# A change to a kernel

A Trainium2 kernel in Tile. Each change is traced through the code before it is run; then its result is given, and at the end why.

## The inputs

From the reference program:

~~~python
D_MODEL = 2048
BATCH = 1
SEQ = 256
DEPTH = 1
CTX_LEN = 256
GRID_W = 64
MIX_W = 2 * D_MODEL
SSD_W = MIX_W // 2
SSD_HEADS = 32
SSD_HEAD_DIM = SSD_W // SSD_HEADS
SSD_GROUPS = 8
SSD_STATE = 128
SSD_CHUNK = 128
CONV_W = 5
MLP_W = MIX_W - SSD_W
MLP_GROUPS = 16
MLP_GROUP_DIM = MLP_W // MLP_GROUPS
MLP_CHUNK = 128
GN = SSD_GROUPS * SSD_STATE
XBC_W = SSD_W + 2 * GN
DT_W = 2 * SSD_HEADS
IN_W = XBC_W + DT_W + SSD_W + 3 * MLP_W
EPS = 1e-6
kernel_name = "hybrid_ssd_chunkmlp_prefix_dit"
_drawn_inputs = setup_inputs
def setup_inputs(seed: int = 0) -> dict:
    key = jax.random.key(seed)
    ks = jax.random.split(key, 20)
    D = D_MODEL
    nrm = jax.random.normal
    x = nrm(ks[0], (BATCH, SEQ, D), jnp.float32)
    c = nrm(ks[1], (BATCH, D), jnp.float32)
    ctx = nrm(ks[2], (BATCH, CTX_LEN, D), jnp.float32)
    c_ctx = nrm(ks[3], (D,), jnp.float32)
    w_ada = nrm(ks[4], (DEPTH, D, 3 * D), jnp.float32) * (0.5 * D ** -0.5)
    b_ada = 0.01 * nrm(ks[5], (DEPTH, 3 * D), jnp.float32)
    g_pre = 1.0 + 0.05 * nrm(ks[6], (DEPTH, D), jnp.float32)
    g_post = 1.0 + 0.05 * nrm(ks[7], (DEPTH, D), jnp.float32)
    w_in = nrm(ks[8], (DEPTH, D, IN_W), jnp.float32) * D ** -0.5
    conv_w = nrm(ks[9], (DEPTH, CONV_W, XBC_W), jnp.float32) * CONV_W ** -0.5
    conv_b = 0.01 * nrm(ks[10], (DEPTH, XBC_W), jnp.float32)
    u_dt = jax.random.uniform(ks[11], (DEPTH, 2, SSD_HEADS), jnp.float32)
    dt0 = jnp.exp(u_dt * (np.log(0.1) - np.log(0.001)) + np.log(0.001))
    dt_bias = dt0 + jnp.log(-jnp.expm1(-dt0))
    a_log = jnp.log(jax.random.uniform(ks[12], (DEPTH, 2, SSD_HEADS), jnp.float32, 1.0, 16.0))
    d_skip = 1.0 + 0.1 * nrm(ks[13], (DEPTH, SSD_HEADS), jnp.float32)
    g_ssd = 1.0 + 0.05 * nrm(ks[14], (DEPTH, SSD_W), jnp.float32)
    g_v = 1.0 + 0.05 * nrm(ks[15], (DEPTH, MLP_W), jnp.float32)
    w_s = nrm(ks[16], (DEPTH, MLP_GROUPS, MLP_CHUNK, MLP_CHUNK), jnp.float32) * (0.5 * MLP_CHUNK ** -0.5)
    b_s = 1.0 + 0.05 * nrm(ks[17], (DEPTH, MLP_GROUPS, MLP_CHUNK), jnp.float32)
    g_mlp = 1.0 + 0.05 * nrm(ks[18], (DEPTH, MLP_W), jnp.float32)
    w_out = nrm(ks[19], (DEPTH, MIX_W, D), jnp.float32) * MIX_W ** -0.5
    return {"x": x, "c": c, "ctx": ctx, "c_ctx": c_ctx, "w_ada": w_ada, "b_ada": b_ada,
            "g_pre": g_pre, "g_post": g_post, "w_in": w_in, "conv_w": conv_w, "conv_b": conv_b,
            "dt_bias": dt_bias, "a_log": a_log, "d_skip": d_skip, "g_ssd": g_ssd, "g_v": g_v,
            "w_s": w_s, "b_s": b_s, "g_mlp": g_mlp, "w_out": w_out}
def setup_inputs(seed=0):
    import zlib
    import numpy as np
    out = dict(_drawn_inputs(seed))
    spreads = {}
    factors = {'ctx': 5.583,
     'c_ctx': 5.269,
     'b_ada': 4.933,
     'g_post': 3.74,
     'conv_b': 8.0,
     'd_skip': 5.914,
     'g_ssd': 5.385,
     'g_v': 8.0,
     'b_s': 6.198,
     'g_mlp': 5.461}
    for name, (base, spread) in spreads.items():
        noise = np.random.default_rng([zlib.crc32(name.encode()), seed]).standard_normal(out[name].shape)
        drawn = base * np.exp(spread * noise) if base else spread * noise
        out[name] = __import__('jax').numpy.asarray(drawn.astype(out[name].dtype))
    for name, factor in factors.items():
        out[name] = (out[name] * factor).astype(out[name].dtype)
    return out
~~~

## The kernel

This version passes the check below. Parts that the changes do not touch are left out, as marked.

~~~python
from contextlib import ExitStack
import concourse.bass as bass
import concourse.tile as tile
from concourse import mybir
from concourse.masks import make_identity
from concourse._compat import with_exitstack
F32 = mybir.dt.float32
F32R = mybir.dt.float32r
BF16 = mybir.dt.bfloat16
AF = mybir.ActivationFunctionType
ALU = mybir.AluOpType
PSUM = bass.MemoryType.PSUM
P = 128
D = 2048
KT = D // P
TOK = 512
EPS = 1e-6
NGRP = 8
FIRST = (0, 1, 2, 3, 12, 13, 15)
REST = tuple(i for i in range(28) if i not in FIRST) + (30, 28, 29, 31)
NST = len(FIRST)
WST = 64 + NST * P
WH = 64 + 3 * P
NSING = 4
KD = 12
XROW = ((6, 7, 8, 9), (10, 11, 12, 13, 14), (), (), (), (), (), (15,))
LAST = (-1, 4, 5, 0, 1, 2, 3, 6)
WSSD = (0, 1, 2, 3, 4, 12, 5, 6, 13, 7, 8, 14, 9, 10, 15, 11)
C_BADA, C_GPRE, C_GSSD, C_GMLP, C_BS, C_CW, C_CB, C_GPOST, NPC = 0, 48, 64, 80, 96, 112, 272, 304, 320
def _tile_order():
    order = []
    for g in range(NGRP):
        order += [2 * g, 2 * g + 1, 16 + g, 24 + g]
    return order
# ... lines 35 to 53 left out
):
    nc = tc.nc
    ORDER = _tile_order()
    def mkpool(**kw):
        return tc.tile_pool(reuse_waits="tile", **kw)
# ... lines 59 to 61 left out
    def load_raw(src, name):
        raw = wp["raw"].tile([P, 2048], F32, tag="raw", name=name)
        nc.sync.dma_start(raw, src)
        return raw
    def split(raw, n, name):
        hi = wp["spl"].tile([P, n], F32R, tag="hi", name=f"hi_{name}")
        lo = wp["spl"].tile([P, n], F32R, tag="lo", name=f"lo_{name}")
        nc.scalar.copy(hi, raw)
        nc.vector.tensor_tensor(lo, raw, hi.bitcast(F32), op=ALU.subtract)
        return hi, lo
    ypad = ctx.enter_context(mkpool(name="ypad", bufs=1, side="right"))
    ypad.tile([P, 120], F32, name="ypad")
    ypool = ctx.enter_context(mkpool(name="ypool", bufs=1, side="right"))
    y = ypool.tile([P, 4, 2, 512], F32, tag="big16", name="y")
# ... lines 76 to 82 left out
    pc = cpool.tile([P, NPC], F32, name="pc")
    nc.scalar.dma_start(pc[:, 0:C_GSSD], pcols[:, 0:C_GSSD])
    ident = cpool.tile([P, P], F32, name="ident")
    make_identity(nc, ident)
    ones = cpool.tile([P, P], F32, name="ones")
    nc.vector.memset(ones, 1.0)
    def tri(pool, name, sgn, strict):
        t = pool.tile([P, P], F32, name=name)
        nc.gpsimd.memset(t, 1.0)
        nc.gpsimd.affine_select(
            out=t, in_=t, pattern=[[sgn, P]], compare_op=ALU.is_gt if strict else ALU.is_ge,
            fill=0.0, base=0, channel_multiplier=-sgn,
        )
        return t
# ... lines 97 to 100 left out
    dsk = cpool.tile([P, 32], F32, name="dsk")
    hab = stp.tile([P, KT, 2, 2], F32, name="hab")
    bab = stp.tile([P, KT, 2], F32, name="bab")
    nc.vector.tensor_scalar(bab[:, :, 0], pc[:, C_BADA + 16 : C_BADA + 32], 1.0, None, op0=ALU.add)
    nc.vector.tensor_copy(bab[:, :, 1], pc[:, C_BADA : C_BADA + 16])
    gate = cpool.tile([P, 32], F32, name="gate")
    nc.gpsimd.memset(gate, 0.0)
    cpool.tile([P, 64], F32, name="cpad")
    hhi = [hpool.tile([P, TOK], F32R, name=f"hhi{k}") for k in range(KT)]
    hlo = [hpool.tile([P, TOK], F32R, name=f"hlo{k}") for k in range(KT)]
    def mm3(ps, whi, wlo, k, start, stop, lat_only=False):
        s = slice(256, 512) if lat_only else slice(0, 512)
        nc.tensor.matmul(ps, lhsT=whi, rhs=hhi[k][:, s], start=start, stop=False)
        nc.tensor.matmul(ps, lhsT=whi, rhs=hlo[k][:, s], start=False, stop=False)
        nc.tensor.matmul(ps, lhsT=wlo, rhs=hhi[k][:, s], start=False, stop=stop)
    def bc(ap, axis, n):
        u = ap.unsqueeze(axis)
        shp = list(u.shape)
        shp[axis] = n
        return u.to_broadcast(shp)
    def yseg(j):
        return y[:, j % 4, j // 4]
# ... lines 123 to 125 left out
    slot = (1, 2, 0, 3)
# ... lines 127 to 129 left out
    at = yseg(0)[:, 256:512].rearrange("p (t h) -> p t h", t=4)
# ... lines 131 to 134 left out
    def spt(shape, name):
        return sps.tile(shape, F32, tag="s", name=name)
    xT = stx.tile([P, KT, TOK], F32, name="xT")
    epsc = stp.tile([P, 1], F32, name="epsc")
    nc.vector.memset(epsc, EPS)
    sc = stp.tile([P, KT, 32], F32, name="sc")
    nc.vector.memset(sc, 0.0)
    sc2 = stp.tile([P, KT, 2], F32, name="sc2")
    nc.sync.dma_start(sc2, ccols)
    sqr = st3.tile([P, WST], F32, tag="wst", name="sqr")[:, 0:512], stp.tile([P, 512], F32, name="sqf")
    cb, cbj = (yseg(2), yseg(3)), yseg(0)
    part = {}
    sel = stp.tile([P, 4, 32], F32, name="sel")
# ... lines 148 to 150 left out
    UNITS = [(kt,) for kt in range(NSING)] + [(m, m + 1) for m in range(NSING, KT, 2)]
    def ada_place(ci):
        if ci < 2 * NSING:
            return ci // 2, 64, 8 * (ci % 2), 8
        return (ci - 2 * NSING) // 4 + NSING, 128, 4 * (ci % 4 - 1), 4
    def ada_load(*cs):
        for ci in cs:
            if ci >= 2 * NSING and ci % 4 == 3:
                ada_load2(ci)
            else:
                ada_raw[ci] = load_raw(wada[ci], f"ada_{ci}")
    ada_ps = {}
    def ada_rows(c):
        u, k0 = c // 2, 8 * (c % 2)
        if k0 == 0:
            ada_ps[u] = spt([P, 512], f"psada{u}")
        ps = ada_ps[u]
        raw = ada_raw.pop(c)
        for kk in range(8):
            g = kk % 4
            nc.tensor.matmul(ps[32 * g : 32 * g + 32, 0:256], lhsT=sc[:, k0 + kk, :], rhs=raw[:, kk * 256 : (kk + 1) * 256],
                             start=k0 == 0 and kk < 4, stop=k0 > 0 and kk >= 4)
    def ada_keep(u):
        cp = st2.tile([P, 256], F32, tag="cp", name=f"adac{u}")
        nc.vector.tensor_copy(cp, ada_ps[u][:, 0:256])
        ada_ps[u] = cp, ada_ps[u][:, 256:260]
    def ada_sum(u):
        cp, pt = ada_ps[u]
        for q in range(2):
            nc.tensor.matmul(pt[:, 2 * q : 2 * q + 2], lhsT=cp[:, q * P : (q + 1) * P], rhs=sel[:, 0, 0:2],
                             start=True, stop=True)
    def ada_one(u):
        pt = ada_ps.pop(u)[1]
        for q in range(2):
            nc.scalar.activation(hab[:, u, q, :], pt[:, 2 * q : 2 * q + 2], AF.Identity, bias=bab[:, u, q : q + 1])
    def ada_mm(ci):
        u, n, k0, nk = ada_place(ci)
        if k0 == 0:
            ada_ps[u] = spt([P, 512], f"psada{u}")
        ps = ada_ps[u]
        raw = ada_raw.pop(ci)
        for kk in range(nk):
            k = k0 + kk
            for g in range(4):
                o = (kk * 4 + g) * n
                nc.tensor.matmul(ps[32 * g : 32 * g + 32, 0:n], lhsT=sc[:, k, :], rhs=raw[:, o : o + n],
                                 start=k == 0, stop=k == (KT if u < NSING else KD) - 1)
    def ada_part(u, i):
        q, v = divmod(i, 2)
        if i == 0:
            part[u] = ada_raw.pop(4 * u - 2 * NSING), st2.tile([P, 4, 2], F32, tag="part", name=f"part{u}")
        raw, acc = part[u]
        nc.vector.scalar_tensor_tensor(cbj, raw[:, q * 512 : (q + 1) * 512], 1.0, cb[v], op0=ALU.mult, op1=ALU.mult,
                                       accum_out=acc[:, q, v : v + 1])
    def ada_bias(u):
        acc = part[u][1]
        m = UNITS[u][0]
        if u == len(UNITS) - 1:
            nc.vector.memset(pc[:, C_GSSD : C_GSSD + 1], 0.0)
            nc.vector.memset(dsk[:, 0:1], 0.0)
        nc.vector.tensor_tensor(acc, acc, bc(bab[:, m : m + 2].rearrange("p k q -> p (k q)"), 2, 2), op=ALU.add)
    def ada_fin(u):
        ps = ada_ps.pop(u)
        n = 64 * len(UNITS[u])
        tr = st2.tile([P, 128], F32, tag="row", name=f"adat{u}")
        nc.vector.transpose(tr[:, 0:n], ps[:, 0:n])
        m = UNITS[u][0]
        b = part.pop(u)[1] if u in part else bc(bab[:, m], 2, 2)
        nc.vector.tensor_tensor(hab[:, m : m + n // 64].rearrange("p k q v -> p (k q) v"),
                                tr[:, 0:n].rearrange("p (q r) -> p q r", r=32)[:, :, 0:2], b, op=ALU.add)
    ET = mybir.EngineType
# ... lines 222 to 224 left out
    def wst_load(kt):
        w = st3.tile([P, WST], F32, tag="wst", name=f"wst{kt}")
        nc.sync.dma_start(w, wst[kt])
        wraw[kt] = w
# ... lines 229 to 231 left out
    def ada_load2(c):
        ada_raw[c] = raw = wp["raw"].tile([P, 2048], F32, tag="raw", name=f"ada_{c}")
        for hf in range(2):
            nc.sync.dma_start(raw[:, hf * 1024 : (hf + 1) * 1024], wada[c][:, hf * 1024 : (hf + 1) * 1024])
    ada_load2(1)
    wraw[0] = st3.tile([P, WST], F32, tag="wst", name="wst0")
# ... lines 238 to 246 left out
    def warm(*ns):
        for n in ns:
            nc.tensor.matmul(psw[:, 0:n], lhsT=ones, rhs=ones[:, 0:1].to_broadcast([P, n]), start=True, stop=True)
    warm(512, 512, 512)
    pcv = [acp.tile([P, 512], F32, tag="acc", name=f"pscb{v}") for v in range(2)]
# ... lines 252 to 276 left out
    rc = stp.tile([P, KT], F32, name="rc")
# ... lines 278 to 286 left out
    for i in range(6):
        psx.append(spt([P, 512], f"psx{i}") if i < 4 else acp.tile([P, 512], F32, tag="acc", name=f"psx{i}"))
# ... lines 289 to 291 left out
    def split_hi(kt, a=0, b=WST):
        if a == 0:
            sp0[kt] = (wp["spl"].tile([P, WST + 64], F32R, tag="hi", name=f"hi_st{kt}"),
                       wp["spl"].tile([P, WST - 64], F32R, tag="lo", name=f"lo_st{kt}"))
        nc.scalar.copy(sp0[kt][0][:, 64 + a : 64 + b], wraw[kt][:, a:b])
    def split_dt(kt):
        hi = sp0[kt][0]
        nc.vector.tensor_tensor(hi[:, 0:64], wraw[kt][:, 0:64], hi[:, 64:P].bitcast(F32), op=ALU.subtract)
    def split_lo(kt, a=64, b=WST):
        hi, lo = sp0[kt]
        nc.vector.tensor_tensor(lo[:, a - 64 : b - 64], wraw[kt][:, a:b], hi[:, 64 + a : 64 + b].bitcast(F32), op=ALU.subtract)
    def scale_x(kt):
        nc.vector.scalar_tensor_tensor(xT[:, kt, :], xT[:, kt, :], pc[:, C_GPRE + kt : C_GPRE + kt + 1], rb,
                                       op0=ALU.mult, op1=ALU.mult)
    def make_h(kt, i):
        t = (hhi[kt], xT[:, kt, :])[i]
        for v, s in enumerate((slice(256, 512), slice(0, 256))):
            nc.scalar.activation(t[:, s], xT[:, kt, s], AF.Identity, bias=hab[:, kt, 1, v : v + 1],
                                 scale=hab[:, kt, 0, v : v + 1])
    def make_hs(kt, i):
        a, b = hab[:, kt, 0], hab[:, kt, 1]
        t = (hhi[kt], xT[:, kt, :])[i]
        nc.scalar.activation(t[:, 256:512], xT[:, kt, 256:512], AF.Identity, bias=b[:, 0:1], scale=a[:, 0:1])
        nc.vector.tensor_scalar(t[:, 0:256], xT[:, kt, 0:256], a[:, 1:2], b[:, 1:2], op0=ALU.mult, op1=ALU.add)
    def make_hl(kt):
        nc.vector.tensor_tensor(hlo[kt], xT[:, kt, :], hhi[kt].bitcast(F32), op=ALU.subtract)
    def dt_tok():
        nc.scalar.copy(zdt, psdt)
        ps = spt([P, 4, 64], "pstok")
        for t in range(4):
            nc.tensor.matmul(ps[:, slot[t], :], lhsT=zdt[:, t * P : (t + 1) * P], rhs=fold, start=True, stop=True)
        nc.vector.tensor_tensor(zt.rearrange("p (t h) -> p t h", t=4), ps, bc(dtc, 1, 4), op=ALU.add)
# ... lines 324 to 356 left out
    STEPS = {"a": ada_mm, "f": ada_fin, "v": lambda ui: ada_part(*ui), "b": ada_bias, "r": ada_rows, "x": scale_x, "e": make_hl, "s": lambda ni: make_hs(*ni), "k": ada_keep, "g": ada_sum, "o": ada_one,
             "h": lambda ni: make_h(*ni), "c": split_hi, "c1": lambda n: split_hi(n, 0, WH), "c2": lambda n: split_hi(n, WH), "d": split_dt, "l": split_lo,
             "l1": lambda n: split_lo(n, 64, WH), "l2": lambda n: split_lo(n, WH)}
    def dt_mm(kt, low):
        nc.tensor.matmul(psdt, lhsT=sp0[kt][0][:, 0:P], rhs=(hhi, hlo)[low][kt], start=kt == 0 and not low,
                         stop=kt == KT - 1 and bool(low))
# ... lines 363 to 419 left out
    cv1 = cvs.enter_context(mkpool(name="cv1", bufs=1))
# ... lines 421 to 428 left out
    def load_to(n):
        while pos[0] < min(n, len(stream)):
            raws[pos[0]] = load_raw(stream[pos[0]], f"w{pos[0]}")
            pos[0] += 1
    def raw_half(u):
        load_to(u // 2 + 3)
        return raws[u // 2][:, (u % 2) * 1024 : (u % 2 + 1) * 1024]
    def split_hi(u):
        raw = raw_half(u)
        hi = wp["spl"].tile([P, 1024], F32R, tag="hi", name=f"hi_w{u}")
        nc.scalar.copy(hi, raw)
        halves[u] = (hi, None)
    def split_lo(u):
        hi = halves[u][0]
        lo = wp["spl"].tile([P, 1024], F32R, tag="lo", name=f"lo_w{u}")
        nc.vector.tensor_tensor(lo, raw_half(u), hi.bitcast(F32), op=ALU.subtract)
        halves[u] = (hi, lo)
    def split_to(n):
        while pos[1] < min(n, 2 * len(stream)):
            u = pos[1]
            raw = raw_half(u)
            if u in hold:
                for q in range(2):
                    rq, t = raw[:, q * 512 : (q + 1) * 512], hold[u] + q
                    nc.scalar.copy(hhi[t], rq)
                    nc.vector.tensor_tensor(hlo[t], rq, hhi[t].bitcast(F32), op=ALU.subtract)
            else:
                halves[u] = split(raw, 1024, f"w{u}")
            pos[1] += 1
    def half(u):
        if pos[1]:
            split_to(u + 4)
        else:
            later(0.1, lambda: split_hi(u + 3))
            later(1.4, lambda: split_lo(u + 3))
        return halves.pop(u)
    queue = []
    now = [0.0]
    seq = [0]
    def later(dt, fn):
        queue.append((now[0] + dt, seq[0], fn))
        seq[0] += 1
    def pump(dt=0.0, flush=False):
        now[0] += dt
        while True:
            due = [q for q in queue if flush or q[0] <= now[0]]
            if not due:
                return
            q = min(due)
            queue.remove(q)
            q[2]()
    done = {}
    def conv_tile(i, src, d0, ds):
        ch = ORDER[i]
        lat = ch >= 24
        n = 256 if lat else 512
        cw = pc[:, C_CW + 5 * i : C_CW + 5 * i + 5]
        l0 = 0 if lat else 256
        T = {}
        def tap0():
            if ch < 16:
                o = cv3.tile([P, n], F32, tag="xs", name=f"xbc{i}")
            else:
                o = cv2.tile([P, n], F32, tag="cs" if lat else "bs", name=f"xbc{i}")
            nc.scalar.activation(o, src, AF.Identity, bias=pc[:, C_CB + i : C_CB + i + 1], scale=cw[:, 2:3])
            T["o"] = o
        def taps():
            o = T["o"]
            o4 = o[:, l0 : l0 + 256].rearrange("p (r t) -> p r t", r=4)
            src4 = src[:, l0 : l0 + 256].rearrange("p (r t) -> p r t", r=4)
            for k in (0, 1, 3, 4):
                s = k - 2
                parts = [(o4, src4, 64)]
                if not lat:
                    parts.append((o[:, 0:256], src[:, 0:256], 256))
                for (a, z, w) in parts:
                    o0, o1 = max(0, -s), w - max(0, s)
                    ao = a[..., o0:o1]
                    zi = z[..., o0 + s : o1 + s]
                    nc.vector.scalar_tensor_tensor(ao, zi, cw[:, k : k + 1], ao, op0=ALU.mult, op1=ALU.add)
        def silu():
            nc.scalar.activation(T["o"], T["o"], AF.Silu)
            done[i] = T["o"]
        later(d0, tap0)
        later(d0 + 0.9, taps)
        later(d0 + ds, silu)
    dtt = cv1.tile([P, 4, 64], F32, name="dtt")
    ed = cv1.tile([P, 384], F32, name="ed")
    acol = yseg(7)[:, 384:512].rearrange("p (a h) -> p a h", a=4)
    arow = yseg(6)[0:32].rearrange("p (a q) -> p a q", a=4)
    acs = drp.tile([2, 32, 2 * P], F32, name="acs")
    eu = ed.rearrange("p (u h) -> p u h", h=32)
    def wctx(t, d):
        return eu[:, 4 + t if d == 0 else t]
    def wlt(d):
        return eu[:, 3 - d]
    eac = ed[:, 192:320].rearrange("p (c d h) -> p c d h", c=2, d=2)
    eat = ed[:, 320:384].rearrange("p (d h) -> p d h", d=2)
    def dt_all():
        nc.scalar.activation(A, A, AF.Exp)
        nc.vector.scalar_tensor_tensor(e, zt, -1.0, zt, op0=ALU.mult, op1=ALU.min)
        split_hi(0)
        nc.scalar.activation(e, e, AF.Exp)
        split_lo(0)
        split_hi(1)
        nc.vector.tensor_scalar(s1, e, 2.0, None, op0=ALU.add)
        nc.vector.reciprocal(s1, s1)
        split_hi(2)
        nc.vector.tensor_tensor(s1, s1, e, op=ALU.mult)
        nc.vector.tensor_tensor(s2, s1, s1, op=ALU.mult)
        nc.vector.tensor_scalar(pl, s2, 2.0 / 15.0, None, op0=ALU.mult)
        split_lo(1)
        for m in (13, 11, 9, 7, 5, 3):
            nc.vector.scalar_tensor_tensor(pl, pl, 2.0 / m, s2, op0=ALU.add, op1=ALU.mult)
        nc.vector.scalar_tensor_tensor(pl, pl, 2.0, s1, op0=ALU.add, op1=ALU.mult)
        nc.vector.scalar_tensor_tensor(dtt.rearrange("p t h -> p (t h)"), zt, 0.0, pl, op0=ALU.max, op1=ALU.add)
        nc.vector.scalar_tensor_tensor(at, dtt, -1.0, bc(A, 1, 4), op0=ALU.mult, op1=ALU.mult)
        split_lo(2)
    def dt_decay():
        psd = spt([P, 384], "psd")
        pu = psd.rearrange("p (u h) -> p u h", h=32)
        a8 = at.rearrange("p t (d h) -> p (t d) h", d=2)
        terms = [
            (tri_lt, slice(0, 3), slice(3, 8, 2)),
            (tri_gt, slice(3, 6), slice(0, 5, 2)),
            (ones, slice(1, 5, 3), slice(3, 5)),
            (tri_le, slice(6, 9, 2), slice(0, 7, 6)),
            (tri_ge, slice(7, 10, 2), slice(1, 8, 6)),
            (ones, slice(10, 12), slice(0, 8, 7)),
        ]
        for n, (m, dst, src) in enumerate(terms):
            nc.tensor.matmul(pu[:, dst, :], lhsT=m, rhs=a8[:, src, :], start=n == 0, stop=n == len(terms) - 1)
        nc.scalar.activation(ed, psd, AF.Exp)
    def dt_weights():
        d8 = dtt.rearrange("p t (d h) -> p (t d) h", d=2)
        nc.vector.tensor_tensor(eu[:, 0:3], eu[:, 0:3], d8[:, 3:8:2], op=ALU.mult)
        nc.vector.tensor_tensor(eu[:, 3:6], eu[:, 3:6], d8[:, 0:5:2], op=ALU.mult)
    def dt_rows():
        psa = spt([32, 4, P], "psa")
        for d in range(2):
            for c in range(2):
                nc.tensor.matmul(psa[:, d * 2 + c, :], lhsT=at[:, 3 * c, d * 32 : (d + 1) * 32],
                                 rhs=tri_le if d == 0 else tri_ge, start=True, stop=True)
        nc.scalar.copy(arow, psa)
    def dt_out():
        for d in range(2):
            nc.gpsimd.dma_start(acs[d], arow[:, 2 * d : 2 * d + 2].rearrange("h c q -> h (c q)"))
        row_load(0, 1)
        row_load(0, 0)
    def dt_cols():
        pst = spt([P, 4, 32], "pst")
        for a in range(4):
            nc.tensor.transpose(pst[:, a, :], arow[:, a, :], ident[0:32, 0:32])
        nc.scalar.mul(acol, pst, -1.0)
    rows_ = {}
    def row_load(g, d):
        if g >= NGRP:
            return
        R = cv1.tile([P, 4, 2, P], F32, tag=f"R{d}", name=f"R{d}_{g}")
        nc.gpsimd.dma_start(R.rearrange("p h c q -> p (h c q)"),
                            acs[d, 4 * g : 4 * g + 4, :].rearrange("h x -> (h x)").unsqueeze(0).partition_broadcast(P))
        rows_[g, d] = R
    gs_ = {}
    def hp(ap):
        return ap.rearrange("p (h q) -> p h q", h=4)
    def by_pe(g, what):
        return what != "x0" if g == 0 else g == NGRP - 1 and what in ("x1", "y")
    def by_parts(g):
        return g > 0
    def sc_parts(g):
        return 0 < g < NGRP - 1
    def turn(T, src, nm):
        nc.vector.transpose(T.rearrange("p (b g c) -> p g b c", b=4, g=4), src.rearrange("p (g b c) -> p g b c", g=4, b=4))
        D = drt.tile([64, 1024], F32, tag="D", name=f"D{nm}")
        nc.sync.dma_start(D.rearrange("(b g a) (i c) -> (a i) (b g) c", b=4, g=4, c=32),
                            T.rearrange("p (u c) -> p u c", c=32))
        return D
    def turned(dst, D):
        for b in range(4):
            nc.sync.dma_start(dst[32 * b : 32 * b + 32].rearrange("p (u c) -> p u c", c=32),
                                D[16 * b : 16 * b + 16, :].rearrange("u (i c) -> i u c", c=32))
    def ssd_x(g, xi):
        S = gs_.setdefault(g, {})
        if xi == 0:
            S["xk"] = cv2.tile([P, 2, 4, P], F32, tag="xk", name=f"xk{g}")
        xt = done.pop(4 * g + xi)
        if not by_pe(g, f"x{xi}"):
            T = cv2.tile([P, 512], F32, tag="tt", name=f"tx{g}{xi}")
            S["Dx", xi] = turn(T, xt, f"x{g}{xi}")
            return
        p = spt([P, 4, P], f"ptx{g}{xi}")
        for t in range(4):
            nc.tensor.transpose(p[:, t, :], xt[:, t * P : (t + 1) * P], ident)
        S["ptx", xi] = p
    def ssd_xc(g, xi):
        xk = gs_[g]["xk"][:, xi]
        if by_pe(g, f"x{xi}"):
            nc.scalar.copy(xk, gs_[g]["ptx", xi])
        else:
            turned(xk.rearrange("p t c -> p (t c)"), gs_[g]["Dx", xi])
    def xtok_(g, t):
        return gs_[g]["xk"][:, :, t].rearrange("p x (h q) -> p x h q", h=2)
    def hx(ap):
        return ap.rearrange("p (x h q) -> p x h q", x=2, h=2)
    def hb(ap):
        return bc(ap.rearrange("p (x h) -> p x h", x=2), 3, 64)
    def ssd_w(g, t=None):
        S = gs_[g]
        h4 = slice(4 * g, 4 * g + 4)
        if t is None:
            S["xw"] = xw = cv1.tile([P, 2, 2, 256], F32, tag="hp", name=f"xw{g}")
        for tt in range(2) if t is None else (t,):
            if t is not None:
                S["xr", t] = cv2.tile([P, 2, 256], F32, tag="tt", name=f"xr{g}{t}")
            for d in range(2):
                o = xw[:, tt, d, :] if t is None else S["xr", t][:, d]
                nc.gpsimd.tensor_tensor(hx(o), xtok_(g, tt), hb(wctx(tt, d)[:, h4]), op=ALU.mult)
    def hi_lo(hi, lo, raw):
        nc.scalar.copy(hi, raw)
        nc.vector.tensor_tensor(lo, raw, hi.bitcast(F32), op=ALU.subtract)
    def pair4(g, nm):
        return [cv1.tile([P, 2, 2, 256], F32R, tag=f"{w}p", name=f"{nm}{w}{g}") for w in "hl"]
    def ssd_wp(g, t):
        S = gs_[g]
        if t == 0:
            S["xp"] = pair4(g, "xw")
        hi_lo(S["xp"][0][:, t], S["xp"][1][:, t], S["xr", t])
    def ssd_bp(g):
        S = gs_[g]
        bp = S["bp"] = cv1.tile([P, 2, 2, P], F32R, tag="yo1", name=f"bp{g}")
        hi_lo(bp[:, 0], bp[:, 1], S["bk"][:, 0:2])
    def ssd_cp(g):
        S = gs_[g]
        cp = S["cp"] = cv1.tile([P, 2, 256], F32R, tag="xl", name=f"cp{g}")
        hi_lo(cp[:, 0], cp[:, 1], done[4 * g + 3])
    def ssd_hp(g):
        S = gs_[g]
        S["hp"] = pair4(g, "hs")
        hi_lo(*S["hp"], S["hs"])
    def ssd_wl(g):
        h4 = slice(4 * g, 4 * g + 4)
        xl = cv1.tile([P, 2, 256], F32, tag="xl", name=f"xl{g}")
        for d in range(2):
            nc.gpsimd.tensor_tensor(hx(xl[:, d, :]), xtok_(g, 2 + d), hb(wlt(d)[:, h4]), op=ALU.mult)
        gs_[g]["xl"] = xl
    def ssd_b(g):
        bt = done[4 * g + 2]
        S = gs_.setdefault(g, {})
        S["bk"] = cv1.tile([P, 4, P], F32, tag="bk", name=f"bk{g}")
        if not by_pe(g, "b"):
            T = cv2.tile([P, 512], F32, tag="tt", name=f"tb{g}")
            S["Db"] = turn(T, bt, f"b{g}")
            return
        p = spt([P, 4, P], f"ptb{g}")
        for t in range(4):
            nc.tensor.transpose(p[:, t, :], bt[:, t * P : (t + 1) * P], ident)
        S["ptb"] = p
    def ssd_bc(g):
        bk = gs_[g]["bk"]
        if by_pe(g, "b"):
            nc.scalar.copy(bk, gs_[g]["ptb"])
        else:
            turned(bk.rearrange("p t c -> p (t c)"), gs_[g]["Db"])
    def ssd_d(g, d, c, h2):
        R = rows_[g, d]
        for h in (h2, h2 + 1):
            nc.scalar.activation(R[:, h, c, :], R[:, h, c, :], AF.Identity,
                                 bias=acol[:, 2 * d + c, 4 * g + h : 4 * g + h + 1])
    def ssd_min(g, c):
        R = rows_[g, 0]
        gs_.setdefault(g, {})["E"] = R
        nc.vector.tensor_tensor(R[:, :, c, :], R[:, :, c, :], rows_[g, 1][:, :, c, :], op=ALU.min)
        if c == 1:
            later(LATER_B.get(g, 0), lambda: row_load(g + 1, 1))
    def ssd_e(g):
        E = gs_[g]["E"]
        nc.scalar.activation(E, E, AF.Exp)
    LATER_B = {}
    def plan_d(d0, g, step, d):
        if g < NGRP:
            for n in range(4):
                later(d0 + n * step, lambda n=n: ssd_d(g, d, n // 2, 2 * (n % 2)))
    def plan_e(d0, g):
        if g < NGRP:
            later(d0, lambda: ssd_min(g, 0))
            later(d0 + 0.7, lambda: ssd_min(g, 1))
            later(d0 + 2, lambda: ssd_e(g))
    def ssd_cb(g):
        S = gs_[g]
        bt, ct = done[4 * g + 2], done[4 * g + 3]
        pcb = spt([P, 2, P], f"pcb{g}")
        for c in range(2):
            nc.tensor.matmul(pcb[:, c, :], lhsT=bt[:, 256 + c * P : 384 + c * P], rhs=ct[:, c * P : (c + 1) * P],
                             start=True, stop=True)
        S["pcb"] = pcb
    def ssd_cbm(g):
        S = gs_[g]
        cbf = cv1.tile([P, 2, P], F32, tag="cbf", name=f"cbf{g}")
        cbb = cv1.tile([P, 2, P], F32, tag="cbb", name=f"cbb{g}")
        nc.vector.tensor_tensor(cbb, S["pcb"], bc(tri_ge, 1, 2), op=ALU.mult)
        nc.vector.tensor_tensor(cbf, S["pcb"], bc(tri_le, 1, 2), op=ALU.mult)
        S["cbf"], S["cbb"] = cbf, cbb
    def ssd_states(g):
        S = gs_[g]
        bk, xl = S["bk"], S["xl"]
        psc = spt([P, 2, 256], f"psc{g}")
        for t in range(2):
            if sc_parts(g):
                bh, bl = (S["bp"][:, i, t] for i in range(2))
                xh, xo = (p[:, t] for p in S["xp"])
                nc.tensor.matmul(psc, lhsT=bh, rhs=xh, start=t == 0, stop=False)
                nc.tensor.matmul(psc, lhsT=bh, rhs=xo, start=False, stop=False)
                nc.tensor.matmul(psc, lhsT=bl, rhs=xh, start=False, stop=t == 1)
            else:
                nc.tensor.matmul(psc, lhsT=bk[:, t, :], rhs=S["xw"][:, t], start=t == 0, stop=t == 1)
        psl = spt([P, 2, 256], f"psl{g}")
        for d in range(2):
            nc.tensor.matmul(psl[:, d, :], lhsT=bk[:, 2 + d, :], rhs=xl[:, d, :], start=True, stop=True)
        S["psc"], S["psl"] = psc, psl
    def ssd_hc(g):
        S = gs_[g]
        S["hs"] = cv1.tile([P, 2, 2, 256], F32, tag="hs", name=f"hs{g}")
        nc.scalar.copy(S["hs"].rearrange("p c d x -> p (c d) x")[:, 0:4:3, :], S["psc"])
    def ssd_hd(g):
        hs, h4 = gs_[g]["hs"], slice(4 * g, 4 * g + 4)
        for d in range(2):
            c = 1 - d
            nc.gpsimd.tensor_tensor(hp(hs[:, c, d, :]), hp(hs[:, 1 - c, d, :]), bc(eat[:, d, h4], 2, 64), op=ALU.mult)
    def ssd_hl(g):
        S = gs_[g]
        for d in range(2):
            hd = S["hs"][:, 1 - d, d, :]
            nc.vector.tensor_tensor(hd, S["psl"][:, d, :], hd, op=ALU.add)
    def ssd_mb(g, c):
        S = gs_[g]
        M = cv1.tile([P, 4, P], F32, tag="M", name=f"M{g}{c}")
        nc.gpsimd.tensor_tensor(M, bc(S["cbb"][:, c, :], 1, 4),
                                bc(dtt[:, 3 * c, 32 + 4 * g : 36 + 4 * g], 2, P), op=ALU.mult)
        S["M"] = M
    def ssd_m(g, c):
        S = gs_[g]
        E, M = S["E"], S["M"]
        for h in range(4):
            nc.vector.scalar_tensor_tensor(M[:, h, :], S["cbf"][:, c, :], dtt[:, 3 * c, 4 * g + h : 4 * g + h + 1],
                                           M[:, h, :], op0=ALU.mult, op1=ALU.add)
        nc.vector.tensor_tensor(E[:, :, c, :], M, E[:, :, c, :], op=ALU.mult)
    def yg(g, c):
        return y[:, g // 2, c, (g % 2) * 256 : (g % 2 + 1) * 256]
    def ssd_sk(g):
        for c in range(2):
            nc.gpsimd.tensor_tensor(hx(yg(g, c)), xtok_(g, 2 + c), hb(dsk[:, 4 * g : 4 * g + 4]), op=ALU.mult)
    def ssd_o(g):
        S = gs_[g]
        ct, hs = done[4 * g + 3], S["hs"]
        S["pso"] = [spt([P, 2, 256], f"pso{g}{c}") for c in range(2)]
        for c in range(2):
            p, cs = S["pso"][c], slice(c * P, (c + 1) * P)
            if by_parts(g):
                ch, cl = (S["cp"][:, i, cs] for i in range(2))
                hh, hl = (q[:, c] for q in S["hp"])
                nc.tensor.matmul(p, lhsT=ch, rhs=hh, start=True, stop=False)
                nc.tensor.matmul(p, lhsT=ch, rhs=hl, start=False, stop=False)
                nc.tensor.matmul(p, lhsT=cl, rhs=hh, start=False, stop=True)
            else:
                nc.tensor.matmul(p, lhsT=ct[:, cs], rhs=hs[:, c], start=True, stop=True)
    def ssd_yo(g, c):
        S = gs_[g]
        h4 = slice(4 * g, 4 * g + 4)
        yo = cv1.tile([P, 2, 256], F32, tag=f"yo{c}", name=f"yo{g}{c}")
        nc.vector.tensor_tensor(yo.rearrange("p d (h q) -> p d h q", h=4),
                                S["pso"][c].rearrange("p d (h q) -> p d h q", h=4),
                                bc(eac[:, c, :, h4], 3, 64), op=ALU.mult)
        S["yo", c] = yo
    def ssd_ya(g, c):
        yo = gs_[g]["yo", c]
        for d in range(2):
            nc.gpsimd.tensor_tensor(yg(g, c), yg(g, c), yo[:, d, :], op=ALU.add)
    def ssd_yd(g):
        S = gs_[g]
        E, xk = S["E"], S["xk"]
        ps = spt([P, 2, 2, P], f"psy{g}")
        for c in range(2):
            for q in range(2):
                for hh in range(2):
                    h = 2 * q + hh
                    nc.tensor.matmul(ps[64 * hh : 64 * hh + 64, c, q, :], lhsT=xk[:, q, 2 + c, hh * 64 : (hh + 1) * 64],
                                     rhs=E[:, h, c, :], start=True, stop=True)
        S["psy"] = ps
    def ssd_yc(g):
        S = gs_[g]
        S["yc"] = cv1.tile([P, 2, 2, P], F32, tag="M", name=f"yc{g}")
        if by_pe(g, "y"):
            nc.scalar.copy(S["yc"], S["psy"])
        else:
            S["Dy"] = turn(S["yc"].rearrange("p c q k -> p (c q k)"), S["psy"].rearrange("p c q k -> p (c q k)"), f"y{g}")
    def ssd_yt(g):
        S = gs_[g]
        if not by_pe(g, "y"):
            S["pty"] = cv1.tile([P, 2, 2, P], F32, tag="yo0", name=f"yz{g}")
            turned(S["pty"].rearrange("p c q k -> p (c q k)"), S["Dy"])
            return
        S["pty"] = spt([P, 2, 2, P], f"pty{g}")
        for c in range(2):
            for q in range(2):
                nc.tensor.transpose(S["pty"][:, c, q, :], S["yc"][:, c, q, :], ident)
    def ssd_yf(g):
        ya = y[:, g // 2, :, (g % 2) * 256 : (g % 2 + 1) * 256]
        nc.vector.tensor_tensor(ya, ya, gs_[g]["pty"].rearrange("p c q k -> p c (q k)"), op=ALU.add)
    LAND = 4.5
    def plan_tile(i, src, d0=0.0, ds=5.2, tx=7.0, tw=1.5, late=0.0, td=0.0):
        g, r = divmod(i, 4)
        conv_tile(i, src, d0, ds)
        lx, lb, ly = (0.7 if by_pe(g, w) else LAND for w in (f"x{r}", "b", "y"))
        if lx == LAND:
            tw = max(tw, 2 * LAND + 3)
        if lb == LAND and g < NGRP - 1:
            late = max(late, {7: 18.0, 15: 20.0}.get(i, 14.0))
        if r < 2:
            later(d0 + tx, lambda: ssd_x(g, r))
            later(d0 + tx + lx, lambda: ssd_xc(g, r))
        if r == 1:
            late_w = lx == LAND
            if sc_parts(g):
                for t in range(2):
                    later(d0 + tx + tw + 1.3 * t, lambda t=t: ssd_w(g, t))
                    later(d0 + tx + tw + WP + 1.5 * t, lambda t=t: ssd_wp(g, t))
            else:
                later(d0 + tx + tw, lambda: ssd_w(g))
            later(d0 + tx + tw + (3 if late_w else 0) + 3 * (g == 1), lambda: ssd_wl(g))
            later(d0 + tx + tw + (6 if late_w else 3) + 3 * (g == 1), lambda: ssd_sk(g))
        if r == 2:
            later(d0 + tx, lambda: ssd_b(g))
            later(d0 + tx + lb, lambda: ssd_bc(g))
            if sc_parts(g):
                later(d0 + tx + BP, lambda: ssd_bp(g))
        if r == 3:
            d0 += late if g < NGRP - 1 else 2.0
            tp = 3.0 if by_parts(g) else 0.0
            for t, fn in [(6, ssd_cb), (6, ssd_states), (6.9, ssd_cbm), (7.6, lambda g: ssd_mb(g, 0)), (8, ssd_hc),
                          (8.7, ssd_hd), (9.4, ssd_hl), (9.5, lambda g: ssd_m(g, 0)), (11.2, lambda g: ssd_mb(g, 1)),
                          (12 + tp, ssd_o), (12.2, lambda g: ssd_m(g, 1)), (13.9 + tp, lambda g: ssd_yo(g, 0)),
                          (14.5 + tp, lambda g: ssd_yo(g, 1)), (14.7 + tp, lambda g: ssd_ya(g, 0)), (15.3 + tp, lambda g: ssd_ya(g, 1)),
                          (16 + td, ssd_yd), (16.9 + td, ssd_yc), (17.2 + td, lambda g: row_load(g + 1, 0)),
                          (16.9 + td + (1.7 if ly < 1 else LAND + 3), ssd_yt), (18.6 + td + (0.7 if ly < 1 else 2 * LAND + 6), ssd_yf)]:
                later(d0 + t, lambda fn=fn: fn(g))
            if by_parts(g):
                later(d0 + 7.2, lambda: ssd_cp(g))
                later(d0 + 10.6, lambda: ssd_hp(g))
            plan_d(d0 + 11, g + 1, 1.5, 1)
            plan_d(d0 + 24 + td, g + 1, 1.0, 0)
            plan_e(d0 + 28.5 + td, g + 1)
    WP, BP = 3.0, 14.5
    dt_all()
    later(7.5, dt_rows)
    later(8, dt_decay)
    later(8.1, dt_out)
    later(9, dt_weights)
    later(9.2, dt_cols)
    later(2.5, lambda: nc.scalar.copy(zq[2], psx[6]))
    plan_tile(0, psx[0], 5, ds=7.5, tx=9.5)
    plan_tile(1, psx[1], 12.5, ds=8.5, tx=12.3)
    plan_tile(2, psx[2], 23.5, ds=7.5, tx=11.5)
    plan_tile(3, psx[3], 29, ds=5, late=2)
    plan_d(17, 0, 1.3, 1)
    plan_d(17.6, 0, 1.3, 0)
    plan_e(22.5, 0)
    plan_tile(12, zq[0], 63, ds=7, tx=9)
    plan_tile(13, zq[1], 80, ds=7, tx=12.5)
    for n, i in enumerate(REST):
        lat = ORDER[i] >= 24
        ps = acp.tile([P, 256 if lat else 512], F32, tag="acc", name=f"psx{i}")
        for hf in range(2):
            whi, wlo = half(2 * n + hf)
            for kk in range(8):
                k = 8 * hf + kk
                w = slice(kk * P, (kk + 1) * P)
                mm3(ps, whi[:, w], wlo[:, w], k, k == 0, k == KT - 1, lat)
                if kk % 2:
                    pump(0.65 if lat else 1.3)
        if i < 8:
            plan_tile(i, ps, ds=7, tx=11.5 if i == 4 else 9, tw=12, late=10)
        else:
            plan_tile(i, ps, td=1.3 if i < 12 else 0, tx=13.0 if i == 30 else 7.0)
        if i == 14:
            plan_tile(15, zq[2], 8, late=10)
    ssq = cpool.tile([P, 3, 2, 4], F32, name="ssq")
    rr = cpool.tile([P, 3, 2], F32, name="rr")
    def rms(i):
        nc.vector.tensor_reduce(rr[:, i, :], ssq[:, i], axis=mybir.AxisListType.X, op=ALU.add)
        nc.vector.tensor_scalar(rr[:, i, :], rr[:, i, :], 1.0 / D, EPS, op0=ALU.mult, op1=ALU.add)
        nc.scalar.activation(rr[:, i, :], rr[:, i, :], AF.Sqrt)
        nc.vector.reciprocal(rr[:, i, :], rr[:, i, :])
    lt = ExitStack()
    gs = ExitStack()
    L_ = {}
    def open_lat():
        cvs.close()
        L_["big"] = ctx.enter_context(mkpool(name="big", bufs=2, side="right"))
        L_["lt2"] = lt.enter_context(mkpool(name="lt2", bufs=2))
        gsp = gs.enter_context(mkpool(name="gsp", bufs=1))
        L_["vt"] = L_["big"].tile([P, 4, 2, 512], F32, tag="b16", name="vt")
        L_["cb2"] = gsp.tile([P, D], F32, name="cb2")
        L_["junk2"] = gsp.tile([P, D], BF16, name="junk2")
        nc.gpsimd.dma_start(L_["cb2"], crow.partition_broadcast(P))
        nc.scalar.activation(L_["cb2"], L_["cb2"], AF.Silu)
    def gate_tile(j):
        raw = load_raw(wada[2 * KT + j], f"gate{j}")
        nc.vector.scalar_tensor_tensor(L_["junk2"], raw, 1.0, L_["cb2"], op0=ALU.mult, op1=ALU.mult,
                                       accum_out=gate[:, j : j + 1])
    def gate_bcast():
        gs.close()
        gp = ctx.enter_context(mkpool(name="gp", bufs=1, side="right"))
        G = gp.tile([P, D], F32, name="G")
        L_["G"] = G
        nc.vector.tensor_tensor(gate[:, 0:16], gate[:, 0:16], pc[:, C_BADA + 32 : C_BADA + 48], op=ALU.add)
        nc.vector.tensor_tensor(gate[:, 0:16], gate[:, 0:16], pc[:, C_GPOST : C_GPOST + 16], op=ALU.mult)
        gt = gp.tile([P, 32], F32, name="gt")
        nc.vector.transpose(gt, gate)
        row = drp.tile([16, P], F32, name="grow")
        for a in range(4):
            nc.gpsimd.dma_start(row[:, 32 * a : 32 * a + 32], gt[32 * a : 32 * a + 16])
        nc.gpsimd.dma_start(G, row.rearrange("j p -> (j p)").unsqueeze(0).partition_broadcast(P))
    def lat_t(kind, j4):
        src = (L_["vt"] if kind == 2 else y)[:, j4]
        T = L_["lt2"].tile([P, 1024], F32, tag="gw", name=f"T{kind}{j4}").rearrange("p (u c) -> p u c", c=P)
        for tk in range(2):
            nc.vector.transpose(T[:, 4 * tk : 4 * tk + 4].rearrange("p u c -> p (u c)"), src[:, tk])
        dst = src.rearrange("p t (j c) -> p (t j) c", c=P)
        for a in range(4):
            for b in range(4):
                nc.gpsimd.dma_start(dst[32 * b : 32 * b + 32, :, 32 * a : 32 * a + 32],
                                    T[32 * a : 32 * a + 32, :, 32 * b : 32 * b + 32])
    def lat_split(kind, j):
        src = (L_["vt"] if kind == 2 else y)[:, j // 4, :, (j % 4) * P : (j % 4 + 1) * P]
        if j % 4 == 0:
            L_["gc"] = L_["lt2"].tile([P, 4], F32, tag="gc", name=f"gc{kind}{j}")
            gcol = (C_GMLP if kind == 2 else C_GSSD) + j
            nc.vector.tensor_copy(L_["gc"], halves[max(halves)][0][:, 0:4].bitcast(F32))
            nc.vector.tensor_copy(L_["gc"], pc[:, gcol : gcol + 4])
        if kind == 2:
            hi, lo = hhi[j][:, 0:256], hlo[j][:, 0:256]
        else:
            hi, lo = L_["yah"][:, j, :], L_["yal"][:, j, :]
        hi, lo = (t.rearrange("p (t c) -> p t c", t=2) for t in (hi, lo))
        gc = L_["gc"][:, j % 4 : j % 4 + 1]
        nc.scalar.mul(hi, src, gc)
        nc.vector.scalar_tensor_tensor(lo, src, gc, hi.bitcast(F32), op0=ALU.mult, op1=ALU.subtract)
    def lat_v(j4, pa):
        for tk in range(2):
            nc.scalar.copy(L_["vt"][:, j4, tk], pa[tk])
            sqj = L_["lt2"].tile([P, 512], BF16, tag="sqj", name=f"sqv{j4}{tk}")
            nc.scalar.activation(sqj, pa[tk], AF.Square, accum_out=ssq[:, 0, tk, j4 : j4 + 1])
        if j4 == 3:
            rms(0)
    def lat_vn(j4):
        cols = slice(j4 * 512, (j4 + 1) * 512)
        gw = L_["lt2"].tile([P, 1024], F32, tag="gw", name=f"gw{j4}")
        gvb, ws = gw[:, 0:512], gw[:, 512:1024].rearrange("p (g q) -> p g q", g=4)
        nc.gpsimd.dma_start(gvb, gv[:, cols].partition_broadcast(P))
        nc.gpsimd.dma_start(ws, wsp[:, 4 * j4 : 4 * j4 + 4, :])
        for tk in range(2):
            vb = L_["vt"][:, j4, tk]
            nc.vector.scalar_tensor_tensor(vb, vb, rr[:, 0, tk : tk + 1], gvb, op0=ALU.mult, op1=ALU.mult)
        L_["ws"] = ws
    def lat_sg(j4):
        ws = L_["ws"]
        L_["sg"] = []
        for tk in range(2):
            p = spt([P, 512], f"psg{j4}{tk}")
            for gi in range(4):
                g = 4 * j4 + gi
                nc.tensor.matmul(p[:, gi * P : (gi + 1) * P], lhsT=ws[:, gi, :],
                                 rhs=L_["vt"][:, j4, tk, gi * P : (gi + 1) * P], start=True, stop=True)
            L_["sg"].append(p)
    def lat_u(j4, pa):
        for tk in range(2):
            ub = L_["lt2"].tile([P, 512], F32, tag="uz", name=f"ub{j4}{tk}")
            nc.scalar.copy(ub, pa[tk])
            p = L_["sg"][tk]
            for gi in range(4):
                g = 4 * j4 + gi
                s = slice(gi * P, (gi + 1) * P)
                nc.vector.scalar_tensor_tensor(L_["vt"][:, j4, tk, s], p[:, s],
                                               pc[:, C_BS + g : C_BS + g + 1], ub[:, s], op0=ALU.add, op1=ALU.mult)
    def lat_z(kind, j4, pa):
        src = (L_["vt"] if kind == 2 else y)[:, j4]
        if kind == 3 and j4 == 0:
            L_["yah"] = L_["big"].tile([P, KT, 256], F32R, tag="b16", name="yah")
            L_["yal"] = L_["big"].tile([P, KT, 256], F32R, tag="b16", name="yal")
        for tk in range(2):
            sz = L_["lt2"].tile([P, 512], F32, tag="uz", name=f"sz{kind}{j4}{tk}")
            nc.scalar.activation(sz, pa[tk], AF.Silu)
            tb = src[:, tk]
            nc.vector.tensor_tensor(tb, tb, sz, op=ALU.mult)
            sqj = L_["lt2"].tile([P, 512], BF16, tag="sqj", name=f"sq{kind}{j4}{tk}")
            nc.scalar.activation(sqj, tb, AF.Square, accum_out=ssq[:, kind - 1, tk, j4 : j4 + 1])
        if j4 == 3:
            rms(kind - 1)
    base = 2 * len(REST)
    for blk in range(16):
        kind, j4 = divmod(blk, 4)
        if blk == 0:
            pa = [acp.tile([P, 512], F32, tag="acc", name="pa00"), spt([P, 512], "pa01")]
        elif blk % 2 == 0:
            pa = [acp.tile([P, 512], F32, tag="acc", name=f"pa{blk}{tk}") for tk in range(2)]
        else:
            pa = [spt([P, 512], f"pa{blk}{tk}") for tk in range(2)]
        if kind == 1:
            later(3 if j4 == 0 else 0, lambda j4=j4: lat_vn(j4))
            later(10, lambda j4=j4: lat_sg(j4))
        for u in range(8):
            whi, wlo = half(base + blk * 8 + u)
            for kk in range(2):
                k = 2 * u + kk
                w = slice(kk * 512, (kk + 1) * 512)
                for tk in range(2):
                    t = slice(256 + tk * P, 256 + (tk + 1) * P)
                    nc.tensor.matmul(pa[tk], lhsT=hhi[k][:, t], rhs=whi[:, w], start=k == 0, stop=False)
                    nc.tensor.matmul(pa[tk], lhsT=hhi[k][:, t], rhs=wlo[:, w], start=False, stop=False)
# ... lines 1048 to 1070 left out
        live = {}
# ... lines 1072 to 1085 left out
    def ofinish(tk, b, c0=0, n=512, own=None):
        t = slice(tk * P, (tk + 1) * P)
        p = bk1[tk * 4 + b][:, c0 : c0 + n] if own is None else own
        for j in range(12, 16):
            wh, wl = (h[4 * (j - 12) + b][:, c0 : c0 + n] for h in (hhi, hlo))
            nc.tensor.matmul(p, lhsT=yah[:, j, t], rhs=wh, start=own is not None and j == 12, stop=False)
            nc.tensor.matmul(p, lhsT=yah[:, j, t], rhs=wl, start=False, stop=False)
            nc.tensor.matmul(p, lhsT=yal[:, j, t], rhs=wh, start=False, stop=j == 15)
    plain = [(j, tk, b) for j in range(16) for b2 in (0, 2) for tk in range(2) for b in (b2, b2 + 1)]
    bk0 = [acp.tile([P, 512], F32, tag="acc", name=f"pm{i}") if i < 2 else spt([P, 512], f"pm{i}") for i in range(8)]
# ... lines 1096 to 1100 left out
    ob = ypool.tile([P, 2, D], F32, tag="big16", name="ob")
    oss = op1.tile([P, 2, 5], F32, name="oss")
    ro = op1.tile([P, 2], F32, name="ro")
# ... lines 1104 to 1106 left out
    bk1 = [acp.tile([P, 512], F32, tag="acc", name=f"pq{i}") if i < 2 else spt([P, 512], f"pq{i}") for i in range(8)]
# ... lines 1108 to 1111 left out
    epso = op1.tile([P, 2], F32, name="epso")
# ... lines 1113 to 1115 left out
    def o_add(p, tk, c0, n):
        o = ob[:, tk, c0 : c0 + n]
        nc.vector.scalar_tensor_tensor(o, p, rr[:, 2, tk : tk + 1], o, op0=ALU.mult, op1=ALU.add)
    def o_sq(tk, i, c0, n):
        sqj = op2.tile([P, 512], BF16, tag="sqo", name=f"sqo{tk}{i}")
        nc.scalar.activation(sqj[:, 0:n], ob[:, tk, c0 : c0 + n], AF.Square, accum_out=oss[:, tk, i : i + 1])
    def o_gate(tk, c0, n):
        b, q = divmod(c0, 512)
        if q == 0:
            ogs[tk, b] = op2.tile([P, 512], F32, tag="og", bufs=5, name=f"og{tk}{b}")
        nc.vector.tensor_tensor(ogs[tk, b][:, q : q + n], ob[:, tk, c0 : c0 + n], L_["G"][:, c0 : c0 + n], op=ALU.mult)
    def o_sum(tk, b):
        o_add(bk1[tk * 4 + b], tk, 512 * b, 512)
        o_sq(tk, b, 512 * b, 512)
        o_gate(tk, 512 * b, 512)
    def o_rec(tk):
        nc.vector.reciprocal(ro[:, tk : tk + 1], ro[:, tk : tk + 1])
    def o_out(tk, b, q):
        cs = slice(b * 512, (b + 1) * 512)
        xb = xf[tk][:, cs]
        nc.vector.scalar_tensor_tensor(xb, ogs[tk, b], ro[:, tk : tk + 1], xb, op0=ALU.mult, op1=ALU.add)
        q.dma_start(out[tk * P : (tk + 1) * P, cs], xb)
# ... lines 1138 to 1141 left out
    pr = acp.tile([P, 512], F32, tag="acc", name="pr")[:, 0:256]
# ... lines 1143 to 1169 left out
    dg = op1.tile([P, P], F32, name="dg")
# ... lines 1171 to 1178 left out
_INS = ["xch", "xtok", "ccols", "crow", "wada", "pcols", "dtp", "dskip", "gv", "wst", "wxbc", "wlat", "wsp", "wout"]
_OUTS = [((256, 2048), "float32")]
# ... lines 1181 to 1224 left out
def kernel(**inputs):
# ... lines 1226 to 1233 left out
    for name in _INS:
        a = _np.ascontiguousarray(laid[name])
        arrays[f"in_{name}_dram"] = a
        args.append(nc.dram_tensor(f"in_{name}_dram", a.shape, _mybir.dt.from_np(a.dtype), kind="ExternalInput").ap())
    for n, (shape, dtype) in enumerate(_OUTS):
        dt = _mybir.dt.from_np(_np.dtype(dtype))
        args.append(nc.dram_tensor(f"out_{n}_dram", shape, dt, kind="ExternalOutput").ap())
# ... lines 1241 to 1245 left out
~~~

## The check

Each version is built for the chip and then run in the instruction-level simulator with its race detector on. The run must end, and the outputs must be finite and agree with the reference within bounds. A version can fail by a data race, a semaphore race, a deadlock, NaN or inf, wrong values, a read of memory that it has not written, or a refusal by the build. The simulator fills memory that was never written with NaN and refuses most reads of bytes that still belong to an earlier tile. Tile gives a tile its slot at its first write; tiles of one tag take their slots in the order in which the code first writes them, while other ready work may be reordered; a deadlock over slots is found when the kernel is built. The race detector takes semaphore waits and drains, with what follows from them, as order. Queue order serves between TensorE's matmuls and transposes, except in the row-tile case below; on another engine it does not order a compute instruction's write after an earlier compute instruction's read, whatever the distance. It also counts as data races, when nothing orders them, two engines on one PSUM bank and 32-partition quadrant, reads included; two matmuls from different row tiles of one tiling mode into one bank and quadrant; and two Pool instructions in which different Q7 cores both read or both write the same 16 partitions, the cores being counted from each operand's start partition. A wait on an engine's compute instruction covers its earlier compute instructions. Most reads of SBUF or PSUM bytes last written under another tensor's name are refused, padding included.

## Change 1, to the kernel above

~~~diff
--- before.py
+++ after.py
@@ -594,7 +594,7 @@
     def by_pe(g, what):
         return what != "x0" if g == 0 else g == NGRP - 1 and what in ("x1", "y")
     def by_parts(g):
-        return g > 0
+        return g in (1, 2, 4, 5, 6)
     def sc_parts(g):
         return 0 < g < NGRP - 1
     def turn(T, src, nm):
@@ -849,9 +849,10 @@
         if r == 1:
             late_w = lx == LAND
             if sc_parts(g):
+                WS = 1.5 * (g == 3)
                 for t in range(2):
-                    later(d0 + tx + tw + 1.3 * t, lambda t=t: ssd_w(g, t))
-                    later(d0 + tx + tw + WP + 1.5 * t, lambda t=t: ssd_wp(g, t))
+                    later(d0 + tx + tw + 1.3 * t + WS, lambda t=t: ssd_w(g, t))
+                    later(d0 + tx + tw + WP + 1.5 * t + WS, lambda t=t: ssd_wp(g, t))
             else:
                 later(d0 + tx + tw, lambda: ssd_w(g))
             later(d0 + tx + tw + (3 if late_w else 0) + 3 * (g == 1), lambda: ssd_wl(g))
@@ -860,10 +861,10 @@
             later(d0 + tx, lambda: ssd_b(g))
             later(d0 + tx + lb, lambda: ssd_bc(g))
             if sc_parts(g):
-                later(d0 + tx + BP, lambda: ssd_bp(g))
+                later(d0 + tx + BP + 7.5 * (g == 3), lambda: ssd_bp(g))
         if r == 3:
-            d0 += late if g < NGRP - 1 else 2.0
-            tp = 3.0 if by_parts(g) else 0.0
+            d0 += late if g < NGRP - 1 else 0.0
+            tp = TP if by_parts(g) else 0.0
             for t, fn in [(6, ssd_cb), (6, ssd_states), (6.9, ssd_cbm), (7.6, lambda g: ssd_mb(g, 0)), (8, ssd_hc),
                           (8.7, ssd_hd), (9.4, ssd_hl), (9.5, lambda g: ssd_m(g, 0)), (11.2, lambda g: ssd_mb(g, 1)),
                           (12 + tp, ssd_o), (12.2, lambda g: ssd_m(g, 1)), (13.9 + tp, lambda g: ssd_yo(g, 0)),
@@ -877,7 +878,7 @@
             plan_d(d0 + 11, g + 1, 1.5, 1)
             plan_d(d0 + 24 + td, g + 1, 1.0, 0)
             plan_e(d0 + 28.5 + td, g + 1)
-    WP, BP = 3.0, 14.5
+    WP, BP, TP = 3.0, 14.5, 8.0
     dt_all()
     later(7.5, dt_rows)
     later(8, dt_decay)
~~~

### Trace

1. The diff, hunk by hunk.
- `by_parts`: groups 3 and 7 leave the split path. They lose `ssd_cp` (`cp`, tag "xl") and `ssd_hp` (tags "hp", "lp"), take `tp = 0`, and `ssd_o` uses the F32 matmul.
- `WS`: `ssd_w(3,t)` (tag "tt", pool cv2) and `ssd_wp(3,t)` (tags "hp", "lp") move 1.5 later.
- `ssd_bp(3)` (tag "yo1", cv1) moves 7.5 later.
- The r == 3 list of group 7 moves 2.0 earlier.
- `TP = 8`: `ssd_o`, `ssd_yo`, `ssd_ya` of groups 1, 2, 4, 5, 6 move 5 later. They touch PSUM tag "s" and tags "yo0", "yo1".

2. Clock. A non-lat tile pumps 8 × 1.3 = 10.4, a lat tile (i%4 == 3) 8 × 0.65 = 5.2. `plan_tile(i)` is called at the tile's end. REST = 4..11, 14, 16..27, 30, 28, 29, 31. Assuming the clock is 0 at the loop's start (tiles 0 to 3, 12, 13 planned at now = 0), the ends are: 4: 10.4, 5: 20.8, 6: 31.2, 7: 36.4, 8: 46.8, 9: 57.2, 10: 67.6, 11: 72.8, 14: 83.2, 16: 93.6, 17: 104, 18: 114.4, 19: 119.6, 23: 156, 27: 192.4, 30: 202.8, 28: 213.2, 29: 223.6, 31: 228.8. `pump` runs due entries by `min`, so code order is time order, except around a `flush` and for entries queued from inside another entry.

3. List bases D for r == 3, where `late = max(late, {7: 18, 15: 20}.get(i, 14))`. D1 = 36.4+18 = 54.4; D2 = 72.8+14 = 86.8 (td 1.3); D3 = 83.2+8+20 = 111.2; D4 = 133.6; D5 = 170; D6 = 206.4; D7 = 228.8.

4. cv1 has `bufs=1`, so each tag has one slot. A new tile's first write waits for every access of the previous tile. A cycle needs such an access behind the blocked write on its queue, or dependent on it or on work behind it. The moved events for a split group are: o at D+20, yo0 D+21.9, yo1 D+22.5, ya0 D+22.7, ya1 D+23.3. Unmoved: yd D+16+td, yc D+16.9+td, yt D+24.4+td (DMA path, `LAND + 3`), yf D+33.6+td.

5. Tag "yo0" holds `yo{g}0`, then `yz{g}`. Is `yz` written before `yo0` has been read? ya0 at D+22.7 precedes yt at D+24.4, so it is not. `yz{g}` is read at yf; the next `yo0` must follow. g1: yf 88, yo0(2) 108.7. g2: yf 121.7, yo0(3) = 111.2+13.9 = 125.1. g3: yf 144.8, yo0(4) 155.5. g6: yf 240, yo0(7) = 228.8+13.9 = 242.7. All are in order. With the old tp of 3 removed and 2.0 removed, the margin is 2.7.

6. Tag "yo1" holds `bp{g}`, then `yo{g}1`. `bp` is read in `ssd_states` (D+6); `yo1` is read at ya1.
- bp(1) = 31.2+9+14.5 = 54.7, states(1) 60.4.
- ya1(1) = 77.7; bp(2) = 67.6+7+14.5 = 89.1, states(2) 92.8.
- ya1(2) = 110.1; bp(3) = 83.2+7+14.5+7.5 = 112.2, states(3) 117.2. The 7.5 shift supplies the order.
- ya1(3) = 126.5; bp(4) = 114.4+21.5 = 135.9, states(4) 139.6.
- ya1(4) = 156.9; bp(5) = 150.8+21.5 = 172.3. ya1(5) = 193.3; bp(6) = 208.7.
- ya1(6) = 229.7; yo1(7) = 243.3.
Each write follows the earlier tile's last read.

7. Tags "hp"/"lp" hold `xp` (`ssd_wp`), then the `hs` pair (`ssd_hp`, D+10.6, read by `ssd_o` at D+20). Does the next group's write land before o(g)? With tw = 12:
- o(1) = 74.4; wp(2,0) = 57.2+7+12+3 = 79.2.
- o(2) = 106.8; wp(3,0) = 80+12.5+12+3+1.5 = 109, wp(3,1) = 110.5, states(3) 117.2.
- Group 3 has no pair; wp(4,0) = 104+22 = 126 follows states(3).
- o(4) = 153.6; wp(5,0) = 140.4+22 = 162.4. o(5) = 190; wp(6,0) = 198.8.
- o(6) = 226.4; `xw7` on tag "hp": `by_pe(7,"x1")` is true, tw = 1.5, `ssd_w(7)` = 223.6+8.5 = 232.1, states(7) 234.8.
No inversion occurs.

8. Tag "xl" holds `xl{g}` (read by states), then `cp{g}` (D+7.2, read by o).
- wl(2) = 57.2+19+3 = 79.2 > 74.4.
- wl(3) = 80+12.5+12+3 = 107.5 > o(2) = 106.8, margin 0.7.
- wl(4) = 126 > states(3); wl(5) = 162.4 > 153.6; wl(6) = 198.8 > 190; wl(7) = 232.1 > 226.4.
All are ordered, the second narrowly.

9. Tag "hs": the split path last reads `hs` at `ssd_hp`; group 3 reads it at o(3) = 123.2, before hc(4) = 141.6. Tag "bk": read by bp and states; `ssd_bc(4)` = 125.9 follows states(3) = 117.2. `ssd_b(7)` at 215.8 and bc at 220.3 follow states(6) = 212.4.

10. Tag "tt" (cv2; its depth is in left-out lines). Sequence near group 3: tx(3,1) 92.5, tx(4,0) 100.6, xr(3,0) 106, xr(3,1) 107.3, tx(4,1) 111. The readers are wp(3,0) 109 and wp(3,1) 110.5, both before 111. Before the change the readers stood at 107.5 and 109, with the same ordering: two `xr` tiles live, then tx(4,1). The required depth stays two.

11. Group 7 moved earlier: are its inputs present when the code is traced? `done[31]` is set by silu at 228.8+5.2 = 234: `conv_tile` is called before `d0 += ...`. `ssd_cb` runs at 234.8. `S["E"]` for group 7: plan_e(D6+28.5) gives min 234.9 and 235.6, exp 236.9; `ssd_m(7,0)` is at 238.3. sk(7) = 235.1 precedes ya0(7) 243.5. Tag "M": `yc6` is read in `turn` at 223.3, mb(7,0) is at 236.4. `rows_` order: yd(6) 222.4, row_load(7,0) 223.6, as before. For group 3, E is ready at D2+28.5+1.3+2 = 118.6 and m(3,0) is at 120.7.

12. Tag "cs" holds `ct`. Group 3 reads `done[15]` at o(3) = 123.2. tap0 of tile 15 is at 91.2, tile 19 at 119.6, tile 23 at 156. `ct2` (72.8) is last read at cp(2) = 94. So at 119.6 `ct3` and `ct4` are live, which needs two slots; at 91.2 `ct2` and `ct3` already need two. With tile 23 after 123.2 the order holds. Group 7's `ct` has no successor.

13. Operands. `matmul(p, lhsT=ct[:, cs], rhs=hs[:, c], start=True, stop=True)`: both F32 in SBUF, output [128, 2, 256] F32 = 2 KiB, one bank. `hs` slots 0 and 3 are written by `ssd_hc`, slots 2 and 1 by `ssd_hd`, so all four are written. F32 without the split loses no accuracy.

14. `y` accumulation: sk, then ya0, ya1, then yf, still in that order for every group, on disjoint columns per group; Tile tracks these accesses.

15. PSUM tag "s". `pso` is live from D+20 to D+22.5; `psy` is freed at yc, D+16.9+td, now before `pso`, so the two do not overlap within a group. Across groups: pso(2) 106.8–109.3 precedes pcb(3) 117.2; pso(6) 226.4–228.9 precedes ptx(7,1) at 230.6. In group 7, pso runs 240.8–243.3, psy from 244.8, overlapping the `pa` tiles of the block loop. The pool depth, the pump steps of that loop and the point of `open_lat` are in left-out lines. o(6) at 226.4 falls within the REST loop, and ya1(6) at 229.7 is earlier than the unchanged yf(6) at 240.

16. Weighing. No slot order is inverted, no read precedes its write, and space does not grow. The riskiest access is the write of `xl3` in `ssd_wl` at 107.5 into the slot of `cp2`, read by `ssd_o(2)`; `(12 + tp, ssd_o)` with D2 = 86.8 places that read at 106.8, ahead of it. A slot deadlock from unseen pool depths remains possible but is not shown by the printed lines. The forecast is a pass.

Verdict before the run: it passes the check (chance of passing: 82 in 100).

### Result

The version passed the check.

## Why change 1 passed

A near version deadlocked:

~~~text
DeadlockException: Deadlock detected!
Tile yo21_2858 (needed by I-2859, InstTensorTensor from kernel.py::798) is waiting for a slot of tag 'yo1' of pool 'cv1' (bufs=1); all of that tag's slots are held by bp3_2783.
Tile w17_3083 (needed by I-3084, InstDMACopy from kernel.py::64) is waiting for a slot of tag 'raw' of pool 'rawp' (bufs=4); all of that tag's slots are held by w13_2585, w14_2723, w15_2854, w16_2955.
If the tiles on a line above must be live at the same time, raise bufs= for their tag or give some of them another tag.
  line 1242, in kernel: with _tile.TileContext(nc) as tc:
~~~

From that version to this one:

~~~diff
--- before.py
+++ after.py
@@ -862,5 +862,5 @@
             later(d0 + tx + lb, lambda: ssd_bc(g))
             if sc_parts(g):
-                later(d0 + tx + BP, lambda: ssd_bp(g))
+                later(d0 + tx + BP + 7.5 * (g == 3), lambda: ssd_bp(g))
         if r == 3:
             d0 += late if g < NGRP - 1 else 0.0
~~~

The rule comes from the code and the check. `cv1` has `bufs=1`, so `bp{g}` and `yo{g}1` share the single slot of tag "yo1", first written in code order, which `later` and `pump` set.

With `TP = 8`, `ssd_yo(2, 1)` stands at 86.8 + 14.5 + 8 = 109.3. In the near version `ssd_bp(3)` stood at 83.2 + 7 + 14.5 = 104.7. So `bp3` took the slot first and keeps it until `ssd_states(3)` at 117.2. The message matches: `yo21_2858` waits for "yo1", held by `bp3_2783`.

The message does not name the rest of the cycle. Likely `ssd_states(3)` needs work behind the blocked `yo21`, such as `ssd_wp(3, 1)` at 110.5. The `w17_3083` line is likely a consequence. The build found the deadlock, so no program resulted.

The same `ssd_bp` line stands in the original kernel. There `tp = 3.0` put `yo21` at 104.3, 0.4 ahead of `bp3`.

This version adds `7.5 * (g == 3)`, which places `bp3` at 112.2: after `yo21`, after its last read `ssd_ya(2, 1)` at 110.1, and before `ssd_states(3)`.

The effect of `WS` alone is not run. The simulator pass settles nothing about the chip.

The trace in hindsight. Step 6 decided it: `ssd_ya(2, 1)` at 110.1 against `ssd_bp(3)` at 112.2, credited to the 7.5 shift, the line whose absence deadlocked the near version. Step 16 ranked `xl3` at 107.5 against 106.8 as riskiest; a version inverting that pair is not run.

Step 2 assumed a clock start of 0, which the printed code confirms: `now = [0.0]`, with no `pump` call before the loop over `REST`. Steps 10, 12 and 15 rested on pool depths, pump steps and the point of `open_lat` in left-out lines. The pass settles those doubts for this build and simulator run: no slot deadlock on "tt", "cs" or "s".

To carry over. When a change delays one user of a `bufs=1` tag that two kinds of tile share, recompute the code order of first writes and last reads for every group. Check especially any group planned at its own offsets, where the next group's tile can come first and hold the slot.
